# A change to a kernel

A Trainium2 kernel in Tile. Each change is traced through the code before it is run; then its result is given, and at the end why.

## The inputs

From the reference program:

~~~python
D_MODEL = 1024
BATCH = 1
SEQ = 1024
DEPTH = 1
GLA_HEADS = 4
GLA_DK = 64
GLA_DV = 128
GLA_QK_DIM = GLA_HEADS * GLA_DK
GLA_V_DIM = GLA_HEADS * GLA_DV
GATE_RANK = 16
GATE_NORMALIZER = 16.0
CHUNK = 64
CONV_DIM = 512
CONV_WIDTH = 3
IN_SPLITS = (GLA_QK_DIM, GLA_QK_DIM, GLA_V_DIM, GLA_V_DIM, GATE_RANK, CONV_DIM, CONV_DIM, CONV_DIM)
IN_DIM = sum(IN_SPLITS)
MIX_DIM = GLA_V_DIM + CONV_DIM
FFN_HIDDEN = int(math.ceil(8 * D_MODEL / 3 / 256) * 256)
PLE_DIM = 256
NORM_EPS = 1e-6
D_MIX = D_MODEL
HEAD_DIM = 64
W_A = D_MIX // 4
W_B = D_MIX // 4
W_C = D_MIX - W_A - W_B
N_HEADS_A = W_A // HEAD_DIM
N_Q_HEADS = W_C // HEAD_DIM
GQA_GROUP = 4
N_KV_HEADS = N_Q_HEADS // GQA_GROUP
KV_W = N_KV_HEADS * HEAD_DIM
CHUNK_2 = 128
CONV_WIDTH_2 = 31
CONV_PAD = CONV_WIDTH_2 // 2
WINDOW = 128
BLOCK = 128
N_BUCKETS = 32
MAX_DISTANCE = 128
LN_EPS = 1e-5
NEG_INF = -1e30
DEEPNORM_ALPHA = (2 * DEPTH) ** 0.25
DEEPNORM_BETA = (8 * DEPTH) ** -0.25
def setup_inputs(seed=0):
    out = dict(first_inputs(seed))
    for name, value in second_inputs(seed + 1).items():
        if name != "x":
            out[name + "_2"] = value
    return out
def setup_inputs(seed=0):
    import zlib
    import numpy as np
    out = dict(_drawn_inputs(seed))
    spreads = {}
    factors = {'b_gate': 3.565,
     'gn_g': 3.135,
     'ln3_g': 8.0,
     'ln_in_b_2': 2.77,
     'gmlp_ln_g_2': 8.0,
     'gmlp_ln_b_2': 51.005,
     'b_spatial_2': 6.169,
     'conv_b_2': 8.0,
     'conv_ln_g_2': 8.0,
     'conv_ln_b_2': 39.028,
     'attn_sink_2': 64.0,
     'rel_bias_2': 5.439,
     'post_ln_b_2': 2.737}
    for name, (base, spread) in spreads.items():
        noise = np.random.default_rng([zlib.crc32(name.encode()), seed]).standard_normal(out[name].shape)
        drawn = base * np.exp(spread * noise) if base else spread * noise
        out[name] = __import__('jax').numpy.asarray(drawn.astype(out[name].dtype))
    for name, factor in factors.items():
        out[name] = (out[name] * factor).astype(out[name].dtype)
    return out
~~~

## The kernel

This version passes the check below. Parts that the changes do not touch are left out, as marked.

~~~python
import math
from contextlib import ExitStack, contextmanager
from functools import partial
import numpy as np
import concourse.bass as bass
import concourse.tile as tile
from concourse import mybir
F32 = mybir.dt.float32
F32R = mybir.dt.float32r
U32 = mybir.dt.uint32
ACTF = mybir.ActivationFunctionType
ALU = mybir.AluOpType
PSUM = bass.MemoryType.PSUM
DRAM = bass.MemoryType.DRAM
S = 1024
D = 1024
NH = 512
FFN = 2816
NF = FFN // 128
ALPHA = 2.0 ** 0.25
GLA_LEVELS = (64, 32, 16, 8, 4, 2, 1)
N_BASE = 14
WIDTH = 1088
V_COLS = (((512, 256),), ((768, 256), (1536, 16)))
KEPT = 4
DOWN = (tuple(range(NF // 2)), tuple(range(NF // 2 - 1, -1, -1)))
VEC_ROWS = ("ln1_g", "ln2_g", "ln3_g", "lnf_g", "ln_in_g_2", "ln_in_b_2", "gn_g", "conv_w",
            "conv_b_2", "conv_ln_g_2", "conv_ln_b_2")
def constants():
# ... lines 30 to 33 left out
    for n in GLA_LEVELS:
        mid = (t // (2 * n)) * (2 * n) + n
        right = t >= mid
        cols.append(np.where(right, (s >= mid) & (s <= t), (s > t) & (s < mid)))
        masks.append(((s // (2 * n) == t // (2 * n)) & (s < mid))[:, right])
    cols.append(s <= t)
    expm = np.stack(cols, 1).astype(np.float32)
    mask = np.stack(masks, 1).astype(np.float32)
# ... lines 42 to 56 left out
class Weights:
    RAW, SPLIT = 3, 3
    def __init__(self, nc, ctx, tc, plan, dram):
        self.nc, self.plan = nc, plan
        self.pool = ctx.enter_context(tc.tile_pool(name="wts", bufs=1))
# ... lines 62 to 65 left out
        for i, (name, _, *spec) in enumerate(plan):
            key = (name, *spec)
            if key in seen:
                t = dram.tile([128, spec[1] * spec[3]], F32, name=f"low{i}")
# ... lines 70 to 72 left out
    def load(self):
        i = self.n_raw
        if i >= len(self.plan):
            return
        name, src, r0, kc, c0, m = self.plan[i]
        t = self.pool.tile([128, WIDTH], F32, tag=f"raw{i % self.RAW}", name=f"wr{i}")
        tv = t[:, :kc * m].rearrange("p (k m) -> p k m", k=kc)
        o = 0
        for c, n in ([(c0, m)] if isinstance(c0, int) else c0):
            self.nc.sync.dma_start(
                out=tv[:, :, o:o + n],
                in_=src[r0:r0 + kc * 128, c:c + n].rearrange("(k p) m -> p k m", p=128),
            )
            o += n
        self.raw[i] = t
        self.n_raw += 1
    def low_tile(self, i):
        return self.pool.tile([128, WIDTH], F32R, tag=f"lo{i % self.SPLIT}", name=f"wl{i}")
    def load_low(self, i):
        if i in self.again and i not in self.low:
            _, _, _, kc, _, m = self.plan[i]
            t = self.low[i] = self.low_tile(i)
            self.nc.sync.dma_start(out=t[:, :kc * m].bitcast(F32), in_=self.again[i])
    def keep(self):
        if self.to_keep is not None:
            i, lo = self.to_keep
            self.nc.sync.dma_start(out=self.kept[i], in_=lo.bitcast(F32))
            self.to_keep = None
    def split(self):
# ... lines 102 to 106 left out
        self.keep()
        name, src, r0, kc, c0, m = self.plan[i]
        n = kc * m
        t = self.raw.pop(i)
        hi = self.pool.tile([128, WIDTH], F32R, tag=f"hi{i % self.SPLIT}", name=f"wh{i}")
# ... lines 112 to 123 left out
    def get(self, *spec):
        i = self.n_used
        assert self.plan[i][0] == spec[0] and self.plan[i][2:] == spec[1:], (self.plan[i], spec)
        while self.n_split <= i:
            self.split()
        self.n_used += 1
        return self.done.pop(i)
    def raw_pair(self, name, *specs):
        out = []
        for spec in specs:
            i = self.n_used
            assert i == self.n_split and self.plan[i][0] == name and self.plan[i][2:] == spec, (self.plan[i], spec)
            while self.n_raw <= i:
                self.load()
            out.append(self.raw.pop(i)[:, :1024])
            self.n_used += 1
            self.n_split += 1
        return out
    def ahead(self, n=1):
        while self.n_split < min(self.n_used + n, len(self.plan)):
            self.split()
class Kernel:
    def __init__(self, tc, ctx, I, out, dbg):
        self.tc, self.nc, self.ctx, self.I, self.out, self.dbg_out = tc, tc.nc, ctx, I, out, dbg or {}
        nc = self.nc
        self.cst = ctx.enter_context(tc.tile_pool(name="cst", bufs=1))
        self.dram = ctx.enter_context(tc.tile_pool(name="scr", bufs=1, space=DRAM))
        self.wts = Weights(nc, ctx, tc, self.weight_plan(), self.dram)
        self.base = ctx.enter_context(tc.tile_pool(name="base", bufs=1))
# ... lines 153 to 155 left out
        self.tmp = ctx.enter_context(tc.tile_pool(name="tmp", bufs=1))
        self.phase = None
        self.n_tmp = {}
        self.psum = self.banks = None
        self.n_name = 0
        self.x_tiles = {}
        self.xT = self.dram.tile([2, 2, 128, 4, NH], F32, name="xT")
        self.hT = self.dram.tile([2, 2, 128, 4, NH], F32, name="hT")
        self.ppT = self.dram.tile([2, 128, 8, NH], F32, name="ppT")
        self.sT = self.dram.tile([NF, 128, 2, NH], F32, name="sT")
        self.w2s = self.dram.tile([8, 2, 128, D], F32, name="w2s")
    def name(self, s):
        self.n_name += 1
        return f"{s}_{self.n_name}"
    def slot(self, shape, dtype=F32, name="sl", base=False):
        base = base or not self.free_slots[False]
        i = self.free_slots[base].pop(0)
        t = (self.base if base else self.extra).tile(shape, dtype, tag=f"s{i}", name=self.name(name))
        self.slot_of[id(t)] = (base, i, t)
        return t
    def release(self, *tiles):
        for t in tiles:
            base, i, _ = self.slot_of.pop(id(t))
            self.free_slots[base].append(i)
    @contextmanager
    def scope(self, n_extra=0):
        pool = self.tc.tile_pool
        with pool(name=self.name("ph"), bufs=1) as phase, pool(name=self.name("ex"), bufs=1) as extra:
            self.phase, self.extra = phase, extra
            self.free_slots[False] = list(range(n_extra))
            yield
            assert len(self.free_slots[False]) == n_extra
            self.free_slots[False] = []
    @contextmanager
    def banks_by(self, **banks):
        with self.tc.tile_pool(name=self.name("ps"), bufs=1, space=PSUM) as psum:
            assert sum(banks.values()) <= 8
            self.psum, self.banks = psum, banks
            yield
    def temp(self, shape, tag, bufs=1, dtype=F32, pool=None):
        k = self.n_tmp.get(tag, 0)
        self.n_tmp[tag] = k + 1
        return (pool or self.phase).tile(shape, dtype, tag=f"{tag}{k % bufs}", name=self.name(tag))
    def t512(self, dtype=F32):
        return self.temp([128, 512], "t", 6, dtype, self.tmp)
    def psg(self, tag="g"):
        k = self.n_tmp.get("ps" + tag, 0)
        self.n_tmp["ps" + tag] = k + 1
        return self.psum.tile([128, 512], F32, tag=f"{tag}{k % self.banks[tag]}", name=self.name(tag))
    def psx(self):
        return self.psg("x")
    def dbg(self, name, ap, at=None):
        if name in self.dbg_out:
            o = self.dbg_out[name]
            self.nc.sync.dma_start(out=o if at is None else at(o), in_=ap)
    def weight_plan(self):
        I = self.I
        plan = []
        def add(name, r0, kc, c0, m):
            plan.append((name, I[name][0], r0, kc, c0, m))
        for hf in range(2):
            for c0, m in self.qk_cols():
# ... lines 218 to 224 left out
        for hf in range(2):
            for m in range(8):
                add("w_out", 0, 8, m * 128, 128)
        for i in range(2):
            add("w_ple_proj", 0, 2, i * 512, 512)
        for f in range(NF):
            add("w_gate_upffn", 0, 8, f * 128, 128)
            add("w_gate_upffn", 0, 8, FFN + f * 128, 128)
# ... lines 233 to 235 left out
        for hf in range(2):
# ... lines 237 to 247 left out
    def qk_cols():
        return ((256, 128), (384, 128), (0, 128), (128, 128))
    @staticmethod
    def rest_cols():
        cols = [1024 + 128 * i for i in range(4)]
        for i in range(4):
            cols += [2064 + 128 * i, 2576 + 128 * i, 1552 + 128 * i]
        return cols
    @staticmethod
    def in2_cols():
        cols = []
        for i in range(2):
            cols += [("bb", 1024 + 128 * i, i), ("ba", 768 + 128 * i, i)]
        cols += [("au", 0, 0), ("au", 128, 1)]
        cols += [("ag", 512, 0), ("ag", 640, 1)]
        cols += [("av", 256, 0)]
        cols += [("bg", 1280, 0), ("bg", 1408, 1)]
        cols += [("ck", 2048, 0), ("cv", 2176, 0)]
        cols += [("cq", 1536 + 128 * i, i) for i in range(4)]
        cols += [("cg", 2304 + 128 * i, i) for i in range(4)]
        return cols
    @classmethod
    def late_cols(cls):
        cols = cls.in2_cols()
        return cols[-4:] + cols[-8:-4]
    def mm3(self, ps, pairs, start=True, stop=True, more=False):
        mm = partial(self.nc.tensor.matmul, skip_group_check=True) if more else self.nc.tensor.matmul
        n = len(pairs)
        for i, ((lh, ll), (rh, rl)) in enumerate(pairs):
            mm(out=ps, lhsT=lh, rhs=rh, start=start and i == 0, stop=False)
            mm(out=ps, lhsT=lh, rhs=rl, start=False, stop=False)
            mm(out=ps, lhsT=ll, rhs=rh, start=False, stop=stop and i == n - 1)
    def gemm(self, ps, w, act, ks=None):
        wh, wl = w
        ks = range(len(act)) if ks is None else ks
        self.mm3(ps, [((wh[:, k, :], wl[:, k, :]), act[k]) for k in ks])
    def gemm_tok(self, ps, act, j, wa, wb):
        sl = slice(j * 128, (j + 1) * 128)
        self.mm3(ps, [((act[k][0][:, sl], act[k][1][:, sl]),
                       ((wa, wb)[k // 4][0][:, k % 4, :], (wa, wb)[k // 4][1][:, k % 4, :])) for k in range(8)])
    def split(self, hi, lo, src, scale=None, eng=None):
        nc = self.nc
        if scale is None:
            nc.scalar.activation(out=hi, in_=src, func=ACTF.Copy)
            (eng or nc.vector).tensor_tensor(out=lo, in0=src, in1=hi.bitcast(F32), op=ALU.subtract)
        else:
            nc.scalar.activation(out=hi, in_=src, func=ACTF.Copy, scale=scale)
            nc.vector.scalar_tensor_tensor(out=lo, in0=src, scalar=scale, in1=hi.bitcast(F32),
                                           op0=ALU.mult, op1=ALU.subtract)
    def alloc_act(self, n=8, base=False):
        tiles, chunks = [], []
        for k in range(0, n, 4):
            w = min(4, n - k)
            h = self.slot([128, w, NH], F32R, "ah", base)
            l = self.slot([128, w, NH], F32R, "al", base)
            tiles += [h, l]
            chunks += [(h[:, j, :], l[:, j, :]) for j in range(w)]
        return tiles, chunks
    def rsqrt(self, out, ps, scale, eps):
        nc = self.nc
        n = out.shape[-1]
        w = self.t512()[:, :n]
        nc.scalar.activation(out=out, in_=ps, func=ACTF.Abs_reciprocal_sqrt, scale=scale, bias=self.eps_ap(eps))
        nc.vector.tensor_scalar(out=w, in0=ps, scalar1=-0.5 * scale, scalar2=-0.5 * eps, op0=ALU.mult, op1=ALU.add)
        self.newton(out, w)
    def neg_rsqrt(self, out, ps, scale, eps):
        nc = self.nc
        w = self.t512()
        nc.scalar.activation(out=out, in_=ps, func=ACTF.Abs_reciprocal_sqrt, scale=scale, bias=self.eps_ap(eps))
        nc.scalar.activation(out=w, in_=out, func=ACTF.Square, scale=math.sqrt(0.5 * scale))
        nc.vector.scalar_tensor_tensor(out=w, in0=ps, scalar=eps / scale, in1=w, op0=ALU.add, op1=ALU.mult)
        nc.vector.scalar_tensor_tensor(out=out, in0=w, scalar=-1.5, in1=out, op0=ALU.add, op1=ALU.mult)
    def newton(self, y, w):
        nc = self.nc
        nc.vector.tensor_tensor(out=w, in0=w, in1=y, op=ALU.mult)
        nc.vector.tensor_tensor(out=w, in0=w, in1=y, op=ALU.mult)
        nc.vector.scalar_tensor_tensor(out=y, in0=w, scalar=1.5, in1=y, op0=ALU.add, op1=ALU.mult)
    def eps_ap(self, eps):
        if eps == 0.0:
            return 0.0
        return self.eps6 if eps == 1e-6 else self.eps5
    def colsum(self, ps, src, split=False, eng=None):
        mm = self.nc.tensor.matmul
        if not split:
            mm(out=ps, lhsT=self.ones, rhs=src, start=True, stop=True)
            return
        hi, lo = self.t512(F32R), self.t512(F32R)
        self.split(hi, lo, src, eng=eng)
        mm(out=ps, lhsT=self.ones_r, rhs=hi, start=True, stop=False)
        mm(out=ps, lhsT=self.ones_r, rhs=lo, start=False, stop=True)
    def load_identity(self):
        self.ident = self.cst.tile([128, 128], F32, name="ident")
        self.nc.sync.dma_start(out=self.ident, in_=self.I["c_ident"])
    def load_constants(self):
        nc, I, cst = self.nc, self.I, self.cst
        self.ones = cst.tile([128, 128], F32, name="ones")
        nc.gpsimd.memset(self.ones, 1.0)
        self.ones_r = cst.tile([128, 128], F32R, name="ones_r")
        nc.gpsimd.tensor_copy(out=self.ones_r, in_=self.ones)
        self.eps6 = cst.tile([128, 1], F32, name="eps6")
        nc.gpsimd.memset(self.eps6, 1e-6)
        self.mhalf = cst.tile([128, 1], F32, name="mhalf")
        nc.gpsimd.memset(self.mhalf, -0.5)
        self.eps5 = cst.tile([128, 1], F32, name="eps5")
        nc.gpsimd.memset(self.eps5, 1e-5)
        self.vec = cst.tile([128, 67], F32, name="vec")
        self.vec2 = cst.tile([128, 62], F32, name="vec2")
# ... lines 355 to 360 left out
        nc, I = self.nc, self.I
        rows = self.t512()
        ps = self.psx()
# ... lines 364 to 373 left out
    def load_taps(self):
        nc = self.nc
        rows = self.t512()
        ps = self.psx()
        nc.sync.dma_start(out=rows[0:62, 0:128],
                          in_=self.I["conv_w_2"][0].rearrange("a b -> (a b)").rearrange("(n p) -> n p", p=128))
        nc.tensor.transpose(ps[:, 0:62], rows[0:62, 0:128], self.ident[0:62, 0:62])
        nc.vector.tensor_copy(out=self.vec2, in_=ps[:, 0:62])
    def v(self, name, i=0):
        c = self.vcol[name] + i
        return self.vec[:, c:c + 1]
    def load_x(self, hf):
        xt, xs = [], []
        for j in range(2):
            t = self.slot([128, 2, D], F32, "x", base=True)
            for i in range(2):
                r0 = hf * NH + (2 * j + i) * 128
                self.nc.sync.dma_start(out=t[:, i, :], in_=self.I["x"][0, r0:r0 + 128, :])
                xt.append(t[:, i, :])
                if hf == 0 and len(xt) == 2:
                    self.wts.load()
            xs.append(t)
        self.x_tiles[hf] = (xt, xs)
        return xt, xs
    def norm_in(self, hf, R):
# ... lines 399 to 401 left out
        ps = [self.psg("gx"[k // 4]) for k in range(8)] if hf == 0 else None
        order = [(j, k) for j in range(4) for k in range(8)] if hf == 0 else [(j, k) for k in range(8) for j in range(4)]
        for j, k in order:
# ... lines 405 to 409 left out
            if j == 3:
                if hf == 0 and k in (0, 4):
                    self.wts.ahead(1 + k // 4)
                self.split(act[k][0], act[k][1], p, self.v("ln1_g", k))
                if hf or k == 0:
                    self.save_xT(hf, k, p)
        if hf == 0:
# ... lines 417 to 434 left out
    def save_xT(self, hf, k, p):
        o = self.t512()
        if k % 2:
            self.nc.scalar.activation(out=o, in_=p, func=ACTF.Copy)
        else:
            self.nc.vector.tensor_copy(out=o, in_=p)
        self.nc.sync.dma_start(out=self.xT[hf, k // 4, :, k % 4, :], in_=o)
    def small_rsqrt(self, ap, scale, eps):
        nc = self.nc
        nc.vector.tensor_scalar(out=ap, in0=ap, scalar1=scale, scalar2=eps, op0=ALU.mult, op1=ALU.add)
        nc.gpsimd.tensor_tensor(out=ap, in0=ap, in1=self.mhalf.to_broadcast(list(ap.shape)), op=ALU.pow)
# ... lines 446 to 478 left out
        ps = self.psx()
# ... lines 480 to 541 left out
    def gla_setup(self):
        nc, I = self.nc, self.I
# ... lines 544 to 557 left out
        self.neg_gn = self.cst.tile([128, 1], F32, name="neg_gn")
# ... lines 559 to 564 left out
    def gla(self, hf, R):
# ... lines 566 to 568 left out
        KQ = {}
        mm = nc.tensor.matmul
        def right(ap, n):
            if len(ap.shape) == 2:
                return ap.rearrange("p (b u n) -> p b u n", u=2, n=n)[:, :, 1, :]
            return ap.rearrange("p g (b u n) -> p g b u n", u=2, n=n)[:, :, :, 1, :]
        def exps(c):
# ... lines 576 to 580 left out
            for g in range(2):
                E = self.temp([128, 9, 128], "E", 2)
# ... lines 583 to 675 left out
            self.colsum(ps, sq)
            r = self.t512()
            self.neg_rsqrt(r, ps, 1.0 / 128, 1e-6)
            nc.vector.scalar_tensor_tensor(out=r, in0=raw[:, h, :], scalar=self.neg_gn, in1=r, op0=ALU.mult,
                                           op1=ALU.mult)
            nc.vector.tensor_tensor(out=g[:, h, :], in0=r, in1=g[:, h, :], op=ALU.mult)
            yield
        self.release(raw)
    def split_mix(self, R):
        mix = []
        R["mix_tiles"] = []
        for src in (R["g"], R["y"]):
            t, a = self.alloc_act(4, True)
            for f in range(4):
                self.split(a[f][0], a[f][1], src[:, f, :])
            mix += a
            R["mix_tiles"] += t
            self.release(src)
        R["mix"] = mix
    def load_xT(self, hf):
        h = [self.slot([128, 4, NH], F32, "h", base=True) for _ in range(2)]
        for i in range(2):
            self.nc.sync.dma_start(out=h[i], in_=self.xT[hf, i])
        return h
    def square_acc(self, acc, src, first, eng=None):
        nc = self.nc
        if first:
            nc.scalar.activation(out=acc, in_=src, func=ACTF.Square)
        else:
            sq = self.t512()
            nc.scalar.activation(out=sq, in_=src, func=ACTF.Square)
            (eng or nc.gpsimd).tensor_tensor(out=acc, in0=sq, in1=acc, op=ALU.add)
    def out_proj(self, hf, R, N):
        nc, W = self.nc, self.wts
        h = N["h"] = self.load_xT(hf)
        if "mix" not in R:
            self.split_mix(R)
        yield
        acc = self.stat[:, hf, :]
        for m in range(8):
            w = W.get("w_out", 0, 8, m * 128, 128)
            ps = self.psg()
            self.gemm(ps, w, R["mix"], ks=(4, 5, 6, 7, 0, 1, 2, 3))
            W.ahead()
            hm = h[m // 4][:, m % 4, :]
            nc.vector.tensor_tensor(out=hm, in0=ps, in1=hm, op=ALU.add)
            self.square_acc(acc, hm, m == 0, nc.vector)
            yield
        self.release(*R["mix_tiles"])
        N["r"] = self.norm_factor(hf, acc)
    def norm_factor(self, hf, acc):
        ps = self.psx()
        self.colsum(ps, acc, True)
        r = self.stat[:, 2 + hf, :]
        self.rsqrt(r, ps, 1.0 / D, 1e-6)
        return r
    def spill_h(self, hf, N):
        for i in range(2):
            self.nc.sync.dma_start(out=self.hT[hf, i], in_=N["h"][i])
    def operand(self, src, name):
        h = self.slot([128, 4, NH], F32R, name)
        l = self.slot([128, 4, NH], F32R, name)
        for k in range(4):
            self.split(h[:, k, :], l[:, k, :], src(k))
        return h, l
    def normed(self, N, i, k):
        hk = N["h"][i][:, k, :]
        self.nc.vector.scalar_tensor_tensor(out=hk, in0=hk, scalar=self.v("ln2_g", 4 * i + k), in1=N["r"],
                                            op0=ALU.mult, op1=ALU.mult)
        return hk
    def first_operands(self, N, A):
        for i, name in enumerate(("A11", "A12")):
            h = self.slot([128, 4, NH], F32R, name)
            l = self.slot([128, 4, NH], F32R, name)
            A[name] = (h, l)
            for k in range(4):
                self.split(h[:, k, :], l[:, k, :], self.normed(N, i, k))
                yield
    def other_operands(self, N, A):
        nc = self.nc
        a11, a12 = N[0]["h"]
        a21, a22 = N[1]["h"]
        def step(name, make):
            h = self.slot([128, 4, NH], F32R, name)
            l = self.slot([128, 4, NH], F32R, name)
            A[name] = (h, l)
            for k in range(4):
                self.split(h[:, k, :], l[:, k, :], make(k))
                yield
        def s3(k):
            self.normed(N[1], 0, k)
            t = self.t512()
            nc.vector.tensor_tensor(out=t, in0=a11[:, k, :], in1=a21[:, k, :], op=ALU.subtract)
            return t
        def s1(k):
            nc.vector.tensor_tensor(out=a21[:, k, :], in0=a21[:, k, :], in1=a22[:, k, :], op=ALU.add)
            return a21[:, k, :]
        def s2(k):
            nc.vector.tensor_tensor(out=a11[:, k, :], in0=a21[:, k, :], in1=a11[:, k, :], op=ALU.subtract)
            return a11[:, k, :]
        def s4(k):
            nc.vector.tensor_tensor(out=a12[:, k, :], in0=a12[:, k, :], in1=a11[:, k, :], op=ALU.subtract)
            return a12[:, k, :]
        yield from step("S3", s3)
        yield from step("A22", lambda k: self.normed(N[1], 1, k))
        yield from step("S1", s1)
        self.release(a22)
        yield from step("S2", s2)
        self.release(a21)
        yield from step("S4", s4)
        self.release(a11, a12)
    def ple_proj(self, pt):
        nc, W = self.nc, self.wts
        yield
        for m in range(8):
            if m % 4 == 0:
                w2 = W.get("w_ple_proj", 0, 2, m * 128, 512)
                if m == 0:
                    W.ahead()
            w = [x[:, :, m % 4 * 128:m % 4 * 128 + 128] for x in w2]
            for hf in range(2):
                ps = self.psg()
                self.gemm(ps, w, self.pT[hf])
                o = self.t512()
                nc.scalar.activation(out=o, in_=ps, func=ACTF.Copy)
                nc.sync.dma_start(out=self.ppT[hf, :, m, :], in_=o)
                yield
        self.release(*pt)
    def up_weights(self, f):
        nc, W = self.nc, self.wts
        wa, wb = W.raw_pair("w_gate_upffn", (0, 8, f * 128, 128), (0, 8, FFN + f * 128, 128))
        b11, b21, b12, b22 = wa[:, 0:512], wa[:, 512:1024], wb[:, 0:512], wb[:, 512:1024]
        if f % 2 == 0:
            tiles = [(W.pool.tile([128, WIDTH], F32R, tag=f"hi{i}", name=self.name("wh"))[:, :1024],
                      W.pool.tile([128, WIDTH], F32R, tag=f"lo{i}", name=self.name("wl"))[:, :1024]) for i in range(3)]
        else:
            if self.up_slots is None:
                self.up_slots = [self.slot([128, 2, 1024], F32R, "wo") for _ in range(3)]
            tiles = [(t[:, 0, :], t[:, 1, :]) for t in self.up_slots]
        if self.up_last is None:
            self.up_last = self.slot([128, 2, 2, 512], F32R, "w4")
        last = (self.up_last[:, f % 2, 0, :], self.up_last[:, f % 2, 1, :])
        t13 = self.temp([128, 2, 512], "sr", 2)
        t24 = self.temp([128, 2, 512], "sr", 2)
        self.split(*tiles[0], wa)
        nc.gpsimd.tensor_tensor(out=t13[:, 0, :], in0=b12, in1=b11, op=ALU.subtract)
        nc.gpsimd.tensor_tensor(out=t13[:, 1, :], in0=b22, in1=b12, op=ALU.subtract)
        nc.gpsimd.tensor_tensor(out=t24[:, 0, :], in0=b22, in1=t13[:, 0, :], op=ALU.subtract)
        self.split(*last, b22)
        self.split(*tiles[1], t13.rearrange("p a b -> p (a b)"))
        nc.gpsimd.tensor_tensor(out=t24[:, 1, :], in0=b21, in1=t24[:, 0, :], op=ALU.subtract)
        W.load()
        W.load()
        self.split(*tiles[2], t24.rearrange("p a b -> p (a b)"))
        def of(pair, i):
            return [x[:, 512 * i:512 * i + 512].rearrange("p (k m) -> p k m", k=4) for x in pair]
        return {"B11": of(tiles[0], 0), "B21": of(tiles[0], 1), "T1": of(tiles[1], 0), "T3": of(tiles[1], 1),
                "T2": of(tiles[2], 0), "T4": of(tiles[2], 1), "B22": of(last, 0)}
    def ffn_up(self, A):
        nc = self.nc
        self.up_slots = self.up_last = None
        def product(ps, a, b, more=False):
            (ah, al), (bh, bl) = A[a], B[b]
            self.mm3(ps, [((bh[:, k, :], bl[:, k, :]), (ah[:, k, :], al[:, k, :])) for k in range(4)], not more,
                     more=more)
        def copy(ps):
            t = self.t512()
            nc.scalar.activation(out=t, in_=ps, func=ACTF.Copy)
            return t
        B = self.up_weights(0)
        for f in range(NF):
            tag = "gx"[f % 2]
            X, Z, V, Y = (self.psg(tag) for _ in range(4))
            product(X, "A11", "B11")
            y1 = copy(X)
            product(Z, "S3", "T3")
            z7 = copy(Z)
            product(X, "A12", "B21", True)
            product(V, "S1", "T1")
            v5 = copy(V)
            nxt = self.up_weights(f + 1) if f + 1 < NF else None
            s1 = self.t512()
            nc.scalar.activation(out=s1, in_=X, func=ACTF.Silu)
            nc.gpsimd.tensor_tensor(out=v5, in0=v5, in1=z7, op=ALU.add)
            product(Z, "A22", "T4", True)
            product(Y, "S2", "T2")
            u2 = y1
            nc.vector.tensor_tensor(out=u2, in0=Y, in1=u2, op=ALU.add)
            s2 = z7
            nc.vector.tensor_tensor(out=s2, in0=Z, in1=u2, op=ALU.add)
            nc.scalar.activation(out=s2, in_=s2, func=ACTF.Silu)
            nc.vector.tensor_tensor(out=v5, in0=v5, in1=u2, op=ALU.add)
            product(V, "S4", "B22", True)
            nc.vector.tensor_tensor(out=v5, in0=v5, in1=s2, op=ALU.mult)
            nc.sync.dma_start(out=self.sT[f, :, 1, :], in_=v5)
            nc.vector.tensor_tensor(out=u2, in0=V, in1=u2, op=ALU.add)
            nc.vector.tensor_tensor(out=u2, in0=u2, in1=s1, op=ALU.mult)
            nc.sync.dma_start(out=self.sT[f, :, 0, :], in_=u2)
            B = nxt
            if 2 <= f < 10:
                nc.sync.dma_start(out=self.bias_scr[f - 2], in_=self.bias_row[f - 2:f - 1, :].to_broadcast([128, 512]))
        for t in A.values():
            self.release(*t)
        self.release(self.up_last, *self.up_slots)
    def ffn_down(self, N):
        nc, W = self.nc, self.wts
        kept = {}
        def chunk(k):
            if k in kept:
                return kept.pop(k)
            raw = self.temp([128, 2, NH], "sr", 2)
            nc.sync.dma_start(out=raw, in_=self.sT[k])
            s = self.slot([128, 4, NH], F32R, "s")
            self.split(s[:, 0:2, :], s[:, 2:4, :], raw)
            return s
        for hf in range(2):
            N[hf]["h"] = [self.slot([128, 4, NH], F32, "h", base=True) for _ in range(2)]
            for i in range(2):
                nc.sync.dma_start(out=N[hf]["h"][i], in_=self.hT[hf, i])
        self.stat = self.slot([128, 4, NH], F32, "stat", base=True)
        for hf in range(2):
            N[hf]["tiles"], N[hf]["act"] = [], []
        early = self.split_w2()
        for part, pairs in enumerate(DOWN):
            ps = [self.psg("gx"[i // 4]) for i in range(8)]
            nxt = [chunk(2 * pairs[0] + kk) for kk in range(2)]
            for n, j in enumerate(pairs):
                w = W.get("w_down", 256 * j, 2, part * 512, 512)
                s = nxt
                W.ahead()
                if n + 1 < len(pairs):
                    nxt = [chunk(2 * pairs[n + 1] + kk) for kk in range(2)]
                next(early, None)
                for half in range(2):
                    for kk in range(2):
                        for i in range(4 * half, 4 * half + 4):
                            m, hf = divmod(i, 2)
                            wt = [x[:, kk, m * 128:(m + 1) * 128] for x in w]
                            self.mm3(ps[i], [(wt, (s[kk][:, hf, :], s[kk][:, 2 + hf, :]))],
                                     start=n == 0 and kk == 0, stop=n == len(pairs) - 1 and kk == 1)
                for kk in range(2):
                    if part == 0 and n >= len(pairs) - KEPT:
                        kept[2 * j + kk] = s[kk]
                    else:
                        self.release(s[kk])
            for hf in range(2):
                tiles, act = self.alloc_act(4, True)
                N[hf]["tiles"] += tiles
                N[hf]["act"] += act
            for i in range(8):
                m, hf = divmod(i, 2)
                hm = N[hf]["h"][part][:, m, :]
                m += 4 * part
                nc.vector.tensor_tensor(out=hm, in0=ps[i], in1=hm, op=ALU.add)
                self.split(*N[hf]["act"][m], hm, self.v("ln3_g", m))
                self.square_acc(self.stat[:, hf, :], hm, m == 0)
        for hf in range(2):
            N[hf]["r"] = self.norm_factor(hf, self.stat[:, hf, :])
    def split_w2(self):
        nc = self.nc
        raw = self.slot([128, 2, D], F32, "w2r")
        parts = [self.slot([128, 2, D], F32R, "w2") for _ in range(2)]
        for k in range(8):
            src, dst = raw[:, k % 2, :], parts[k % 2]
            nc.sync.dma_start(out=src, in_=self.I["w_out_2"][0, k * 128:(k + 1) * 128, :])
            self.split(dst[:, 0, :], dst[:, 1, :], src)
            nc.sync.dma_start(out=self.w2s[k].rearrange("a p m -> p a m"), in_=dst.bitcast(F32))
            if k == 7:
                self.release(raw, *parts)
            yield
    def load_pT(self):
        nc = self.nc
        pt = self.slot([128, 8, 256], F32, "p")
        nc.sync.dma_start(out=pt, in_=self.I["p"][0, 0].rearrange("(j p) c -> p j c", p=128))
        self.pT = {}
        tiles = []
        for hf in range(2):
            t = self.slot([128, 4, NH], F32R, "pT")
            tiles.append(t)
            self.pT[hf] = [(t[:, k, :], t[:, 2 + k, :]) for k in range(2)]
            for k in range(2):
                ps = self.psx()
                for j in range(4):
                    nc.tensor.transpose(ps[:, j * 128:(j + 1) * 128], pt[:, 4 * hf + j, k * 128:(k + 1) * 128], self.ident)
                self.split(*self.pT[hf][k], ps)
        self.release(pt)
        return tiles
    def ple(self, hf, N):
        nc, W = self.nc, self.wts
        h, act, r = N["h"], N["act"], N["r"]
        acc_q, acc_z = self.stat[:, hf, :], self.statz[:, hf, :]
        for m in range(8):
            wg = W.get("w_ple_gate", 0, 8, m * 128, 128)
            pp = self.t512()
            nc.sync.dma_start(out=pp, in_=self.ppT[hf, :, m, :])
            pg = self.psg()
            self.gemm(pg, wg, act)
            W.ahead()
            t = self.t512()
            nc.vector.tensor_tensor(out=t, in0=pg, in1=r, op=ALU.mult)
            nc.scalar.activation(out=t, in_=t, func=ACTF.Sigmoid)
            nc.vector.tensor_tensor(out=t, in0=pp, in1=t, op=ALU.mult)
            hm = h[m // 4][:, m % 4, :]
            nc.vector.tensor_tensor(out=hm, in0=t, in1=hm, op=ALU.add)
            self.square_acc(acc_q, hm, m == 0, nc.vector)
            nc.scalar.activation(out=hm, in_=hm, func=ACTF.Copy, scale=self.v("lnf_g", m))
            if m == 0:
                nc.scalar.activation(out=acc_z, in_=hm, func=ACTF.Copy)
            else:
                nc.vector.tensor_tensor(out=acc_z, in0=hm, in1=acc_z, op=ALU.add)
            yield
        self.release(*N["tiles"])
        N["accs"] = (acc_q, acc_z)
    def norm_mid(self, hf, N):
        nc = self.nc
        h = N["h"]
        acc_q, acc_z = N["accs"]
        pz, pq = self.psx(), self.psx()
        self.colsum(pz, acc_z)
        self.colsum(pq, acc_q)
        mean = acc_z
        nc.scalar.activation(out=mean, in_=pz, func=ACTF.Copy, scale=1.0 / D)
        qs = self.stat[:, 2 + hf, :]
        nc.vector.tensor_scalar(out=qs, in0=pq, scalar1=1e-5 / D, scalar2=1e-5 * 1e-6, op0=ALU.mult, op1=ALU.add)
        acc = acc_q
        for m in range(8):
            hm = h[m // 4][:, m % 4, :]
            nc.vector.tensor_tensor(out=hm, in0=hm, in1=mean, op=ALU.subtract)
            self.square_acc(acc, hm, m == 0, nc.vector)
            yield
        pv = self.psx()
        self.colsum(pv, acc)
        nc.vector.scalar_tensor_tensor(out=qs, in0=pv, scalar=1.0 / D, in1=qs, op0=ALU.mult, op1=ALU.add)
        f = mean
        nc.scalar.activation(out=f, in_=qs, func=ACTF.Abs_reciprocal_sqrt)
        nc.vector.tensor_scalar(out=qs, in0=qs, scalar1=-0.5, scalar2=None, op0=ALU.mult)
        self.newton(f, qs)
        yield
        tiles, act = self.alloc_act(8, hf == 1)
        for m in range(8):
            hm = h[m // 4][:, m % 4, :]
            nc.vector.tensor_tensor(out=hm, in0=hm, in1=f, op=ALU.mult)
            g, b = self.v("ln_in_g_2", m), self.v("ln_in_b_2", m)
            nc.scalar.activation(out=act[m][0], in_=hm, func=ACTF.Identity, scale=g, bias=b)
            nc.scalar.activation(out=hm, in_=hm, func=ACTF.Identity, scale=g, bias=b)
            nc.vector.tensor_tensor(out=act[m][1], in0=hm, in1=act[m][0].bitcast(F32), op=ALU.subtract)
            yield
        N["tiles"], N["act"] = tiles, act
    def spill_x2(self, hf, N):
        nc = self.nc
        h = N["h"]
        for t in range(4):
            for k in range(2):
                ps = self.psx()
                for j in range(4):
                    ins = nc.tensor.transpose(ps[:, j * 128:(j + 1) * 128], h[k][:, j, t * 128:(t + 1) * 128], self.ident)
                    if j == 0:
                        self.tc.keep_in_program_order(ins)
                o = self.t512()
                nc.scalar.activation(out=o, in_=ps, func=ACTF.Copy, scale=ALPHA)
                r0 = hf * NH + t * 128
                nc.sync.dma_start(out=self.xres[r0:r0 + 128, k * 512:(k + 1) * 512], in_=o)
                yield
        self.release(*h)
    def setup2(self):
        nc, I = self.nc, self.I
        cst = self.temp
        hot = self.t512()
        nc.sync.dma_start(out=hot[0:32, :], in_=I["c_hot"])
        rb = cst([32, 8], "rb", 1, F32, self.cst)
        nc.sync.dma_start(out=rb, in_=I["rel_bias_2"])
        far = self.t512()
        nc.sync.dma_start(out=far[0:8, :], in_=I["c_far"])
        ps = self.psx()
        nc.tensor.matmul(out=ps[0:8, :], lhsT=rb, rhs=hot[0:32, :], start=True, stop=True)
        row = self.t512()
        nc.vector.tensor_tensor(out=row[0:8, :], in0=ps[0:8, :], in1=far[0:8, :], op=ALU.add)
        self.bias_row = self.dram.tile([8, 512], F32, name="bias_row")
        nc.sync.dma_start(out=self.bias_row, in_=row[0:8, :])
        scr = self.dram.tile([8, 128, 512], F32, name="bias_scr")
        self.bias_scr = scr
        self.xres = self.dram.tile([S, D], F32, name="xres")
        self.sink = cst([128, 8], "sink", 1, F32, self.cst)
        nc.sync.dma_start(out=self.sink, in_=I["attn_sink_2"].to_broadcast([128, 8]))
    def load_bias(self):
        nc = self.nc
        self.bias = [self.temp([128, 4, 384], f"bias{i}") for i in range(2)]
        for h in range(8):
            base = self.bias_scr[h, 0:1, 127:128]
            src = bass.AP(base.tensor, base.offset, [[511, 128], [1, 384]])
            nc.sync.dma_start(out=self.bias[h // 4][:, h % 4, :], in_=src)
    def after_ple(self, N):
        yield from self.norm_mid(1, N[1])
        self.release(self.stat, self.statz)
        for hf in range(2):
            yield from self.spill_x2(hf, N[hf])
    def mix2(self, N):
        nc, W, I = self.nc, self.wts, self.I
        Y = {}
        ypad = [self.slot([128, 30 + S], F32, "ypad") for _ in range(2)]
        for t in ypad:
            nc.gpsimd.memset(t[:, 0:15], 0.0)
            nc.gpsimd.memset(t[:, 15 + S:], 0.0)
        conv_steps = None
        rest = self.after_ple(N)
        self.q = self.k = None
        cols = self.in2_cols()
        order = [(c, (hf,)) for hf in range(2) for c in cols[:8]] + [(c, (0, 1)) for c in cols[8:-8]]
        order += [(c, (0,)) for c in cols[-8:]]
        for (kind, c0, i), halves in order:
            if kind == "cq" and i == 0:
                for _ in conv_steps:
                    pass
                self.conv_out(ypad)
            if kind == "av":
                self.spatial_setup()
                wa = W.get("w_in_2", 0, 4, c0, 256)
                wb = W.get("w_in_2", 512, 4, c0, 256)
                av = self.slot([128, 8, 256], F32, "av")
                for t in range(8):
                    ps = self.psg()
                    self.gemm_tok(ps[:, 0:256], N[t // 4]["act"], t % 4, wa, wb)
                    if t == 0:
                        W.ahead()
                    nc.scalar.activation(out=av[:, t, :], in_=ps[:, 0:256], func=ACTF.Gelu_apprx_tanh)
                    if t % 4 == 3:
                        self.spatial_norm(av[:, t - 3:t + 1, :])
                self.av = av
                continue
            w = W.get("w_in_2", 0, 8, c0, 128)
            for hf in halves:
                ps = self.psg()
                self.gemm(ps, w, N[hf]["act"])
                if hf == halves[0]:
                    W.ahead()
                sl = slice(hf * NH, (hf + 1) * NH)
                if kind == "bb":
                    Y[hf] = self.t512()
                    nc.scalar.activation(out=Y[hf], in_=ps, func=ACTF.Sigmoid)
                elif kind == "ba":
                    nc.vector.tensor_tensor(out=ypad[i][:, 15 + hf * NH:15 + (hf + 1) * NH], in0=ps, in1=Y[hf], op=ALU.mult)
                elif kind == "au":
                    if i == 0 and hf == 0:
                        self.au = self.slot([128, 2, S], F32, "au", base=True)
                    nc.scalar.activation(out=self.au[:, i, sl], in_=ps, func=ACTF.Gelu_apprx_tanh)
                elif kind == "ag":
                    t = self.t512()
                    nc.scalar.activation(out=t, in_=ps, func=ACTF.Silu)
                    nc.gpsimd.tensor_tensor(out=self.au[:, i, sl], in0=self.au[:, i, sl], in1=t, op=ALU.mult)
                elif kind == "bg":
                    if i == 0 and hf == 0:
                        self.bg = self.slot([128, 2, S], F32, "bg", base=True)
                    nc.scalar.activation(out=self.bg[:, i, sl], in_=ps, func=ACTF.Silu)
                elif kind == "ck":
                    if hf == 0:
                        self.kst = [self.slot([128, 2, S], F32R, "kst", base=True) for _ in range(2)]
                    for kv in range(2):
                        src = ps[64 * kv:64 * kv + 64, :]
                        khi, klo = self.kst[0][:, kv, sl], self.kst[1][:, kv, sl]
                        for d in range(2):
                            nc.scalar.activation(out=khi[64 * d:64 * d + 64], in_=src, func=ACTF.Copy)
                        for d in range(2):
                            nc.vector.tensor_tensor(out=klo[64 * d:64 * d + 64], in0=src,
                                                    in1=khi[64 * kv:64 * kv + 64].bitcast(F32), op=ALU.subtract)
                elif kind == "cv":
                    if hf == 0:
                        self.vst = self.slot([128, 8, 2, 2, 64], F32R, "vst", base=True)
                    t = self.t512()
                    nc.scalar.activation(out=t, in_=ps, func=ACTF.Copy)
                    px = self.psx()
                    for j in range(4):
                        nc.tensor.transpose(px[:, j * 128:(j + 1) * 128], t[:, j * 128:(j + 1) * 128], self.ident)
                    px = px.rearrange("p (a k d) -> p a k d", a=4, k=2)
                    self.split(self.vst[:, 4 * hf:4 * hf + 4, :, 0], self.vst[:, 4 * hf:4 * hf + 4, :, 1], px)
                elif kind == "cq":
                    if i == 0 and hf == 0:
                        self.q = [self.slot([128, 4, NH], F32, "q", base=True) for _ in range(2)]
                    nc.scalar.activation(out=self.q[0][:, i, :], in_=ps, func=ACTF.Copy, scale=0.125)
                elif kind == "cg":
                    if i == 0 and hf == 0:
                        self.cg = [self.slot([128, 4, NH], F32, "cg", base=True) for _ in range(2)]
                    nc.scalar.activation(out=self.cg[0][:, i, :], in_=ps, func=ACTF.Silu)
            if kind == "ba" and i == 1 and halves[-1] == 1:
                conv_steps = self.conv31(ypad)
            for _ in range(2 if halves[-1] else 3):
                next(rest, None)
            if conv_steps is not None and halves == (0, 1):
# ... lines 1163 to 1195 left out
    def conv_out(self, ypad):
# ... lines 1197 to 1201 left out
        for sl in halves:
            s = self.t512()
            nc.vector.tensor_tensor(out=s, in0=a[:, 0, sl], in1=a[:, 1, sl], op=ALU.add)
            sums.append(self.psx())
            self.colsum(sums[-1], s, True)
        accs = []
        for sl, ps in zip(halves, sums):
# ... lines 1209 to 1212 left out
            for ct in range(2):
                self.square_acc(acc, a[:, ct, sl], ct == 0, nc.vector)
            accs.append(self.psx())
            self.colsum(accs[-1], acc, True)
        for sl, ps in zip(halves, accs):
# ... lines 1218 to 1227 left out
        nc, I = self.nc, self.I
# ... lines 1229 to 1240 left out
        ps = self.psx()
# ... lines 1242 to 1279 left out
    def att_scores(self, c, kv):
# ... lines 1281 to 1287 left out
        for par in range(2):
# ... lines 1289 to 1293 left out
            nc.gpsimd.tensor_tensor(out=t[o], in0=src, in1=t[r].bitcast(F32), op=ALU.subtract)
            qs.append(t)
        for i in range(4):
            ps = self.psg("s")
# ... lines 1298 to 1345 left out
    def finish_setup(self):
        nc, I = self.nc, self.I
# ... lines 1348 to 1352 left out
        for k in range(8):
            if k < 3:
                hi = self.wts.pool.tile([128, D], F32R, tag=f"hi{k}", name=f"w2h{k}")
                lo = self.wts.pool.tile([128, D], F32R, tag=f"lo{k}", name=f"w2l{k}")
            elif k == 3:
                hi = self.wts.pool.tile([128, D], F32R, tag="raw1", name=f"w2h{k}")
                lo = self.wts.pool.tile([128, D], F32R, tag="raw2", name=f"w2l{k}")
# ... lines 1360 to 1362 left out
            for i, t in enumerate((hi, lo)):
                nc.sync.dma_start(out=t.bitcast(F32), in_=self.w2s[k, i])
            self.w2.append((hi, lo))
    def finish(self, c, ycs):
        nc = self.nc
        tok = slice(c * 128, (c + 1) * 128)
        if c % 2:
            res = self.wts.pool.tile([128, D], F32, tag="raw0", name=self.name("res"))
        else:
            res = self.temp([128, D], "res", 1)
        nc.sync.dma_start(out=res, in_=self.xres[tok, :])
        ps = [self.psg(), self.psg()]
        for k0, nk in ((0, 4), (4, 2), (6, 2)):
# ... lines 1376 to 1401 left out
    def run(self):
        nc = self.nc
        R = [{}, {}]
        N = [{}, {}]
        with self.banks_by(g=4, x=4):
# ... lines 1407 to 1422 left out
            with self.scope(4):
                A = {}
# ... lines 1425 to 1442 left out
        with self.banks_by(s=2, t=3, o=1, g=2), self.scope():
# ... lines 1444 to 1449 left out
            for n, (c, kv) in enumerate(units):
                if n + 1 < len(units):
                    ready.append(self.att_scores(*units[n + 1]))
                if c < 2:
                    for _ in range(2):
                        next(late, None)
                else:
# ... lines 1457 to 1462 left out
                    next(fin, None)
                ycs.append(self.att_values(c, kv, ready.pop(0)))
                if fin is not None:
                    next(fin, None)
# ... lines 1467 to 1469 left out
    def gla_all(self, R):
        for hf in range(2):
            yield from self.gla(hf, R[hf])
            yield from self.gla_norm(R[hf])
        self.split_mix(R[1])
def run_both(a, b, na, nb, only_a=False):
    ia = ib = 0
    a_on = b_on = True
    while a_on or (b_on and not only_a):
        if a_on and (not b_on or ia * nb <= ib * na):
            ia += 1
            a_on = next(a, StopIteration) is not StopIteration
        else:
            ib += 1
            b_on = next(b, StopIteration) is not StopIteration
def emit(tc, I, out, dbg=None):
    with ExitStack() as ctx:
        Kernel(tc, ctx, I, out, dbg).run()
_INS = ["x", "p", "ln1_g", "w_in", "w_gate_up", "b_gate", "conv_w", "gn_g", "w_out", "ln2_g", "w_gate_upffn",
# ... lines 1489 to 1491 left out
def kernel(**inputs):
# ... lines 1493 to 1497 left out
    aps = {
        name: nc.dram_tensor(name, a.shape, mybir.dt.from_np(a.dtype), kind="ExternalInput").ap()
        for name, a in arrays.items()
    }
    out = nc.dram_tensor("result", (1, S, D), F32, kind="ExternalOutput").ap()
# ... lines 1503 to 1507 left out
~~~

## The check

Each version is built for the chip and then run in the instruction-level simulator with its race detector on. The run must end, and the outputs must be finite and agree with the reference within bounds. A version can fail by a data race, a semaphore race, a deadlock, NaN or inf, wrong values, a read of memory that it has not written, or a refusal by the build. The simulator fills memory that was never written with NaN and refuses most reads of bytes that still belong to an earlier tile. Tile gives a tile its slot at its first write; tiles of one tag take their slots in the order in which the code first writes them, while other ready work may be reordered; a deadlock over slots is found when the kernel is built.

## Change 1, to the kernel above

~~~diff
--- before.py
+++ after.py
@@ -798,7 +798,7 @@
                 self.gemm(ps, w, self.pT[hf])
                 o = self.t512()
                 nc.scalar.activation(out=o, in_=ps, func=ACTF.Copy)
-                nc.sync.dma_start(out=self.ppT[hf, :, m, :], in_=o)
+                nc.scalar.dma_start(out=self.ppT[hf, :, m, :], in_=o)
                 yield
         self.release(*pt)
     def up_weights(self, f):
@@ -835,45 +835,58 @@
         nc = self.nc
         self.up_slots = self.up_last = None
         def product(ps, a, b, more=False):
-            (ah, al), (bh, bl) = A[a], B[b]
+            (ah, al), (bh, bl) = A[a], b
             self.mm3(ps, [((bh[:, k, :], bl[:, k, :]), (ah[:, k, :], al[:, k, :])) for k in range(4)], not more,
                      more=more)
         def copy(ps):
             t = self.t512()
             nc.scalar.activation(out=t, in_=ps, func=ACTF.Copy)
             return t
-        B = self.up_weights(0)
-        for f in range(NF):
+        def begin(f, B):
             tag = "gx"[f % 2]
             X, Z, V, Y = (self.psg(tag) for _ in range(4))
-            product(X, "A11", "B11")
+            product(X, "A11", B["B11"])
             y1 = copy(X)
-            product(Z, "S3", "T3")
+            if f < 2:
+                product(X, "A12", B["B21"], True)
+            return X, Z, V, Y, y1
+        def end(f, B, banks, nxt):
+            X, Z, V, Y, y1 = banks
+            product(Z, "S3", B["T3"])
             z7 = copy(Z)
-            product(X, "A12", "B21", True)
-            product(V, "S1", "T1")
+            if f >= 2:
+                product(X, "A12", B["B21"], True)
+            product(V, "S1", B["T1"])
             v5 = copy(V)
-            nxt = self.up_weights(f + 1) if f + 1 < NF else None
+            out = nxt()
             s1 = self.t512()
             nc.scalar.activation(out=s1, in_=X, func=ACTF.Silu)
             nc.gpsimd.tensor_tensor(out=v5, in0=v5, in1=z7, op=ALU.add)
-            product(Z, "A22", "T4", True)
-            product(Y, "S2", "T2")
+            product(Z, "A22", B["T4"], True)
+            product(Y, "S2", B["T2"])
             u2 = y1
             nc.vector.tensor_tensor(out=u2, in0=Y, in1=u2, op=ALU.add)
             s2 = z7
             nc.vector.tensor_tensor(out=s2, in0=Z, in1=u2, op=ALU.add)
             nc.scalar.activation(out=s2, in_=s2, func=ACTF.Silu)
             nc.vector.tensor_tensor(out=v5, in0=v5, in1=u2, op=ALU.add)
-            product(V, "S4", "B22", True)
+            product(V, "S4", B["B22"], True)
             nc.vector.tensor_tensor(out=v5, in0=v5, in1=s2, op=ALU.mult)
             nc.sync.dma_start(out=self.sT[f, :, 1, :], in_=v5)
             nc.vector.tensor_tensor(out=u2, in0=V, in1=u2, op=ALU.add)
             nc.vector.tensor_tensor(out=u2, in0=u2, in1=s1, op=ALU.mult)
             nc.sync.dma_start(out=self.sT[f, :, 0, :], in_=u2)
-            B = nxt
             if 2 <= f < 10:
                 nc.sync.dma_start(out=self.bias_scr[f - 2], in_=self.bias_row[f - 2:f - 1, :].to_broadcast([128, 512]))
+            return out
+        B = [self.up_weights(0)]
+        first = [begin(0, B[0])]
+        B.append(self.up_weights(1))
+        first.append(begin(1, B[1]))
+        end(0, B[0], first[0], lambda: None)
+        nxt = end(1, B[1], first[1], lambda: self.up_weights(2))
+        for f in range(2, NF):
+            nxt = end(f, nxt, begin(f, nxt), lambda: self.up_weights(f + 1) if f + 1 < NF else None)
         for t in A.values():
             self.release(*t)
         self.release(self.up_last, *self.up_slots)
@@ -1034,7 +1047,7 @@
                 o = self.t512()
                 nc.scalar.activation(out=o, in_=ps, func=ACTF.Copy, scale=ALPHA)
                 r0 = hf * NH + t * 128
-                nc.sync.dma_start(out=self.xres[r0:r0 + 128, k * 512:(k + 1) * 512], in_=o)
+                nc.scalar.dma_start(out=self.xres[r0:r0 + 128, k * 512:(k + 1) * 512], in_=o)
                 yield
         self.release(*h)
     def setup2(self):
~~~

### Trace

1. The hunks, in order.
 - `ple_proj`: the store of `o` into `self.ppT` moves from `nc.sync` to `nc.scalar`. It touches the t512 tags and DRAM `ppT`.
 - `ffn_up`, `product`: the right operand arrives as a pair `b` instead of a key into `B`.
 - `ffn_up`, `begin(f, B)`: takes four banks of "g" or "x", runs A11·B11 into X and copies it to `y1`. For f < 2 it also runs A12·B21 into X.
 - `ffn_up`, `end(f, B, banks, nxt)`: the rest of one trip, with tiles `z7`, `v5`, `s1` and the call `nxt()`.
 - `ffn_up`, driver: weights 0, begin 0, weights 1, begin 1, end 0, end 1 (which makes weights 2), then one begin and one end per f from 2 to 21.
 - `spill_x2`: the store into `self.xres` moves to `nc.scalar`.

2. `ppT` store. `o` is written by `nc.scalar.activation` and read by `nc.scalar.dma_start`. A DMA issued from ACT is HWDGE, according to the Trainium skill's page "DMA: Bandwidth & Descriptors", and a plain f32-to-f32 copy needs no cast. Being on the same queue as the producer does not by itself order the DMA's read behind the write, but both accesses go through the tile `o`, so the data dependency is recorded and gets a semaphore. The later read `in_=self.ppT[hf, :, m, :]` in `ple` goes through the DRAM tile `ppT`, also tracked. Closed.

3. `xres` store. It has the same form: `o` from a scalar Copy, then a scalar DMA to a DRAM tile that `finish` reads by `in_=self.xres[tok, :]`. The tile dependency covers it. Closed.

4. Operand names. `product(X, "A11", B["B11"])` passes the list `[hi, lo]` made by `of(pair, i)`, and `(bh, bl) = A[a], b` unpacks it. All of B11, B21, T1, T3, T2, T4, B22 are keys of the returned dict. `end(0, ..., lambda: None)` returns None and the value is dropped. `end(1, ...)` returns `up_weights(2)`, which is `nxt` for f = 2. In the loop the lambda reads `f`, but it is called inside the same `end`, so late binding does no harm. At f = 21 it yields None. Closed.

5. PSUM banks. The pool is `banks_by(g=4, x=4)`. `begin(0)` takes four "g" tiles and `begin(1)` four "x" tiles, so eight distinct banks are live. The X group in f = 0: A11·B11 has start=True, then `copy(X)`, then A12·B21 with start=False into the same bank. The clear happened at the first matmul, and no other group shares that bank, so the second product adds. The same holds for Z and V in `end`. `begin(2)` takes the "g" banks again, whose last readers are in `end(0)`, written before it. Closed.

6. Weight tiles. `up_weights(0)` writes hi0..2 and lo0..2, plus `up_last[:, 0]`. `up_weights(1)` writes `up_slots` and `up_last[:, 1]`. So both sets fit side by side while nothing of f = 0 has finished. `up_weights(2)` rewrites hi/lo from inside `end(1)`. Does f = 0 still read them? Its last product, `product(V, "S4", B["B22"], True)`, is in `end(0)`, written earlier, and the half of `up_last` is likewise past its last reader. The slots are the same count as before: `up_last` at f = 0, three at f = 1, with no release between. Raw weights and the "sr" tags have no reader outside `up_weights` itself, so their order of use is unchanged: pair 0, two loads, pair 1, two loads. Closed.

7. t512 tags. `t512` is `self.temp([128, 512], "t", 6, dtype, self.tmp)`: tag `t{k % 6}` in a pool with bufs=1, so the seventh call after some call takes the same single slot. Neither `up_weights` nor `psg` calls t512, and `self.split` with scale None takes none visibly. (`Kernel.split` is printed in full: it takes none.) Let the first call in `ffn_up` be number k. The calls now come in this order:
 - k: y1 of f = 0
 - k+1: y1 of f = 1
 - k+2: z7 of f = 0
 - k+3: v5 of f = 0
 - k+4: s1 of f = 0
 - k+5: z7 of f = 1
 - k+6: v5 of f = 1, slot of k
 - k+7: s1 of f = 1, slot of k+1

8. Is v5 of f = 1 safe on the slot of y1 of f = 0? The last accesses of y1(0) are the two multiplies and the DMA `out=self.sT[f, :, 0, :], in_=u2` in `end(0)`, all written before and needing nothing from f = 1. The Copy waits for that DMA and then goes on. Closed.

9. Is s1 of f = 1 safe on the slot of y1 of f = 1? Its first write is `nc.scalar.activation(out=s1, in_=X, func=ACTF.Silu)` in `end(1)`. After it in the code come accesses of y1(1) under the name u2: `tensor_tensor(out=u2, in0=Y, in1=u2, op=ALU.add)`, the read into `s2`, the read into `v5`, `in0=V, in1=u2`, `in0=u2, in1=s1`, and the DMA to `sT[1, :, 0, :]`. So y1(1) is still live when s1(1) wants its only slot.

10. Can either side give way? The slot is freed only once every accessor of y1(1) is done, and one of them is `nc.vector.tensor_tensor(out=u2, in0=u2, in1=s1, op=ALU.mult)`, which reads s1(1). s1(1) cannot be written until it has the slot. Silu waits for the release of y1(1); the release waits for the multiply; the multiply waits for Silu. This is a closed cycle, independent of the starting k, since only the distance 6 counts, and independent of how ready work is reordered.

11. Did the earlier code have it? There the calls per f were y1, z7, v5, s1, so s1 stood three after its y1, and the next call on y1's slot came in the following f. For f ≥ 2 the new driver again gives y1, z7, v5, s1, distance 3. For f = 0 the distance is 4. Only f = 1 has distance 6, because three tiles of `end(0)` lie between `begin(1)` and `end(1)`.

12. Weighing. The PSUM groups, weight tiles, operand names and both moved DMAs close. The slot cycle on the t tags at f = 1 holds on every schedule, and a slot cycle is found when the kernel is built, before any data could go wrong. The forecast is a deadlock over the slot shared by `y1` and `s1` of f = 1.

Verdict before the run: it deadlocks (chance of passing: 3 in 100).

### Result

The version deadlocked.

~~~text
DeadlockException: Deadlock detected!
Tile h_775_7042 (needed by I-7044, InstDMACopy from kernel.py::907) is waiting for a slot of tag 's8' of pool 'base' (bufs=1); all of that tag's slots are held by A12_427_3860.
Tile h_776_7043 (needed by I-7045, InstDMACopy from kernel.py::907) is waiting for a slot of tag 's0' of pool 'base' (bufs=1); all of that tag's slots are held by A12_428_3861.
Tile h_777_7046 (needed by I-7048, InstDMACopy from kernel.py::907) is waiting for a slot of tag 's1' of pool 'base' (bufs=1); all of that tag's slots are held by S3_439_3992.
Tile h_778_7047 (needed by I-7049, InstDMACopy from kernel.py::907) is waiting for a slot of tag 's2' of pool 'base' (bufs=1); all of that tag's slots are held by S3_440_3993.
Tile w2r_796_7091 (needed by I-7094, InstDMACopy from kernel.py::953) is waiting for a slot of tag 's10' of pool 'base' (bufs=1); all of that tag's slots are held by A22_454_4061.
Tile t_522_4470 (needed by I-4471, InstActivation from kernel.py::863) is waiting for a slot of tag 't5' of pool 'tmp' (bufs=1); all of that tag's slots are held by t_508_4328.
Tile wr79_4844 (needed by I-4845, InstDMACopy from kernel.py::82) is waiting for a slot of tag 'raw1' of pool 'wts' (bufs=1); all of that tag's slots are held by wr76_4590.
Tile x_533_4643 (needed by I-4647, InstMatmult from kernel.py::277) is waiting for a slot of tag 'x2' of pool 'ps_1' (bufs=1); all of that tag's slots are held by x_504_4312.
Tile wr81_4975 (needed by I-4976, InstDMACopy from kernel.py::82) is waiting for a slot of tag 'raw0' of pool 'wts' (bufs=1); all of that tag's slots are held by wr78_4721.
Tile wr83_5100 (needed by I-5101, InstDMACopy from kernel.py::82) is waiting for a slot of tag 'raw2' of pool 'wts' (bufs=1); all of that tag's slots are held by wr80_4846.
Tile x_560_4900 (needed by I-4917, InstMatmult from kernel.py::277) is waiting for a slot of tag 'x3' of pool 'ps_1' (bufs=1); all of that tag's slots are held by x_534_4644.
[cut]
~~~

## Trying a fix

Steps 9 and 10 found this: `t_522`, waiting at line 863 for `t5`, is `s1` of f = 1, and its holder `t_508` is `y1` of f = 1. The repair must shorten that six-call distance; taking `s1` in `begin`, where X is already complete, needs no new space.

~~~diff
--- before.py
+++ after.py
@@ -848,9 +848,12 @@
             product(X, "A11", B["B11"])
             y1 = copy(X)
+            s1 = None
             if f < 2:
                 product(X, "A12", B["B21"], True)
-            return X, Z, V, Y, y1
+                s1 = self.t512()
+                nc.scalar.activation(out=s1, in_=X, func=ACTF.Silu)
+            return X, Z, V, Y, y1, s1
         def end(f, B, banks, nxt):
-            X, Z, V, Y, y1 = banks
+            X, Z, V, Y, y1, s1 = banks
             product(Z, "S3", B["T3"])
             z7 = copy(Z)
@@ -860,6 +863,7 @@
             v5 = copy(V)
             out = nxt()
-            s1 = self.t512()
-            nc.scalar.activation(out=s1, in_=X, func=ACTF.Silu)
+            if f >= 2:
+                s1 = self.t512()
+                nc.scalar.activation(out=s1, in_=X, func=ACTF.Silu)
             nc.gpsimd.tensor_tensor(out=v5, in0=v5, in1=z7, op=ALU.add)
             product(Z, "A22", B["T4"], True)
~~~

The calls become y1(0), s1(0), y1(1), s1(1), z7(0), v5(0), z7(1), v5(1). The last two reuse the slots of y1(0) and s1(0), both finished in `end(0)`; `begin(2)` reuses that of y1(1), finished in `end(1)`. The number of calls and the space stay the same, and Silu reads X after its second product. The remaining risk is a fault that the deadlock hid, in weight slots or the moved DMAs, which looks small. Chance of passing: 90 in 100.

The patched version passed the check.

The pass confirms that taking `s1` in `begin` removes the slot cycle; the patched version was not run on a chip. It cures the fault and keeps the reordered trips and both moved stores, none proven alone. It adds a wait: `z7` of f = 1 now takes the slot of `y1` of f = 0 and waits for its store. "The repair must shorten that six-call distance" is too strong: a separate tag for either tile would also do.

## Why change 1 failed

A tag `t{k % 6}` with bufs=1 lends its one slot again at the sixth call after, and the slot is free only when every accessor of the earlier tile is done. No accessor may therefore need the tile that waits. The six-call distance comes from `temp` and `t512`. Before the change `s1` came three calls after its `y1`, with no other trip's calls between them, so the two had different tags.

On a chip. The build stops while the instructions are being ordered, so no program exists and nothing reaches a chip.

The trace in hindsight. The list in step 7 and steps 9 and 10 decided it, and the message confirms the pair.
Step 7 says "the seventh call after some call takes the same single slot"; it is the sixth call after, as its own list shows (k+6 on the slot of k).
Step 8 says "the two multiplies"; only the one with `in0=u2, in1=s1` touches y1(0), the other multiplies v5 by s2.
Step 6 says the "sr" tags "have no reader outside `up_weights` itself"; `chunk` in `ffn_down` also takes "sr" tiles, though only in code written after `ffn_up`. The raw tags are used outside it too, by `split` of `Weights`, `finish_setup` and `finish`.
The patched version keeps the two moved stores and the bank order, and with them it satisfies the check.

To carry over. When a software-pipelined loop starts one trip's first part before the previous trip's rest, recount the calls on each rotating tag between a tile's first write and its last use, prologue trips included. If a later tile on the same tag with bufs=1 is needed, directly or through other instructions, for any use of the earlier one, the slots deadlock.
